# A change to a kernel

A Trainium2 kernel in raw Bass for eight cores. Each change is traced through the code before it is run; then its result is given, and at the end why.

## The inputs

From the reference program:

~~~python
D_MODEL = 1024
BATCH = 1
SEQ = 1024
DEPTH = 1
MEM_LEN = 256
HEAD_DIM = 64
POOL_WINDOWS = (2, 4, 8, 16)
POOL_GROUPS = len(POOL_WINDOWS)
POOL_WIDTH = D_MODEL // 4
POOL_CH = POOL_WIDTH // POOL_GROUPS
SB_WIDTH = D_MODEL // 2
SB_HEADS = SB_WIDTH // HEAD_DIM
MEM_HEADS = 4
MEM_WIDTH = D_MODEL // 4
MEM_HEAD_DIM = MEM_WIDTH // MEM_HEADS
MIX_WIDTH = POOL_WIDTH + SB_WIDTH + MEM_WIDTH
IN_SPLITS = (POOL_WIDTH, POOL_WIDTH, SB_WIDTH, SB_WIDTH, SB_WIDTH, SB_WIDTH, MEM_WIDTH, MEM_WIDTH)
IN_WIDTH = sum(IN_SPLITS)
Q_BLOCK = 128
EPS = 1e-6
DEPTH_2 = 2
N_A = DEPTH_2 // 2
N_B = DEPTH_2 - N_A
CONV_CH = D_MODEL
CONV_W = 3
N_HEADS = D_MODEL // HEAD_DIM
N_KV_HEADS = 4
GROUP = N_HEADS // N_KV_HEADS
WINDOW = 128
BLOCK = 128
ROT_DIM = HEAD_DIM // 4
ROPE_THETA = 500000.0
NEG_INF = -1e30
_drawn_inputs = setup_inputs
def setup_inputs(seed=0):
    out = dict(first_inputs(seed))
    for name, value in second_inputs(seed + 1).items():
        if name != "x":
            out[name + "_2"] = value
    return out
def setup_inputs(seed=0):
    import zlib
    import numpy as np
    out = dict(_drawn_inputs(seed))
    spreads = {}
    factors = {'norm_g': 3.92,
     'mem_norm_g': 8.0,
     'q_norm_g': 8.0,
     'k_norm_g': 8.0,
     'ln_a_2': 2.787,
     'ln_kv_2': 8.0,
     'k_norm_2': 8.0,
     'ln_b_2': 8.0,
     'q_norm_2': 8.0,
     'sinks_2': 64.0}
    for name, (base, spread) in spreads.items():
        noise = np.random.default_rng([zlib.crc32(name.encode()), seed]).standard_normal(out[name].shape)
        drawn = base * np.exp(spread * noise) if base else spread * noise
        out[name] = __import__('jax').numpy.asarray(drawn.astype(out[name].dtype))
    for name, factor in factors.items():
        out[name] = (out[name] * factor).astype(out[name].dtype)
    return out
~~~

## The kernel

This version passes the check below. Parts that the changes do not touch are left out, as marked.

~~~python
import numpy as np
import concourse.bass as bass
from concourse import mybir
from contextlib import ExitStack
F32 = mybir.dt.float32
F32R = mybir.dt.float32r
U32 = mybir.dt.uint32
ACT = mybir.ActivationFunctionType
ALU = mybir.AluOpType
AX = mybir.AxisListType.X
CORES = 8
P = 128
D = 1024
KC = D // P
S = 1024
HALF = 512
OWN = S // CORES
# ... lines 18 to 20 left out
T0 = S - W
WU = W + 16
U0 = S - WU
M = 256
EPS = 1e-6
PAIRS = 4
BLOCKS = S // P
UNITS = 4 * PAIRS
# ... lines 29 to 35 left out
B_K, B_Q, B_V = (0, 7, 12, 17), (1, 8, 13, 18), (2, 10, 15, 20)
# ... lines 37 to 58 left out
IN_ORDER = B_V + (B_K[0], B_Q[0]) + STAGE1 + tuple(range(B_OUT1, B_K2))
assert sorted(IN_ORDER) == list(range(B_K2))
def slot_of(b):
    if b in B_V:
        return B_V.index(b)
# ... lines 64 to 70 left out
for _n, _b in enumerate(IN_ORDER):
    _same = [a for a in IN_ORDER[:_n] if SLOT[a] == SLOT[_b]]
    SLOT_TURN[_b] = 1 + sum(a not in B_V for a in _same)
    SLOT_LAST[_b] = _same[-1] if _same else None
PLAIN = B_V + tuple(range(B_MEM, B_MEM + 4)) + tuple(range(B_OUT1, B_OUT1 + KC))
# ... lines 76 to 103 left out
for _p in range(PAIRS):
    BLOCK_USE.update({B_K[_p]: f"k{_p}1", B_Q[_p]: f"q{_p}", B_V[_p]: "v7", B_SG[_p]: f"sg{_p}"})
# ... lines 106 to 117 left out
V_G1, V_GM, V_GA, V_GKV, V_GB, V_CONV, V_PS, V_QG, V_KG, V_QG2, V_KG2, V_SINK, V_EPS, V_END = (
# ... lines 119 to 135 left out
def key_blocks(u):
    half = unit(u)[2]
    return [(c, 4 * (1 - half) + c // P - first_col(u) // P) for c in range(first_col(u), HALF, P)]
# ... lines 139 to 142 left out
def build(nc, xT, memT, wall, poolw, consts, vecs, gainq, cnt, win, rope, ropeq, out):
    ctx = ExitStack()
    with ctx:
# ... lines 146 to 148 left out
        xh, xl = at("xh", 0, [KC, S], F32R), at("xl", 32, [KC, S], F32R)
        xv, xw = at("xv", 0, [KC, S], F32), at("xw", 32, [KC, S], F32)
        whi, wraw, wlo, whf, raw = [], [], [], [], []
        values = []
        for name, kb, n in (("a", 64, EARLY), ("b", 112, LATE - EARLY), ("c", 145, 2), ("e", 164.25, 2)):
            split = at(f"weights_{name}", kb, [n, 2, KC, P], F32R)
            block_in = at(f"weights_in_{name}", kb, [n, 2, KC, P], F32)
            if name == "a":
                values = [split[:, :, 0], split[:, :, 1], block_in[:, :, 1], split.bitcast(F32)[:, :, 0]]
# ... lines 158 to 163 left out
        xin = at("xin", 96, [KC, S], F32)
        vst = at("vst", 96, [2 * PAIRS, BLOCKS, P], F32R)
        xs = at("xs", 96, [KC, W], F32)
        rbc, cst = at("rbc", 128, [S], F32), at("cst", 132, [C_END], F32)
        later, never = at("later", 135, [P], F32R), at("never", 135.5, [P], F32R)
        vec = at("vec", 136, [V_END], F32)
# ... lines 170 to 173 left out
        kraw = [at(f"kraw{n}", 139 + 4 * n, [S], F32) for n in range(3)]
# ... lines 175 to 177 left out
        mq = at("mq", 156, [2, 2, HALF], F32)
# ... lines 179 to 184 left out
        h_y, h_sel = at("h_y", 186.5, [PAIRS, 2], F32), at("h_sel", 186.5625, [16], F32)
        h_low, h_all = at("h_low", 147, [2 * PAIRS, 64], F32), at("h_all", 149, [2 * PAIRS, 64], F32)
# ... lines 187 to 192 left out
        vtok = at("vtok", 187, [BLOCKS, HALF], F32)
        vback = [at(f"vback{n}", kb, [4, HALF], F32) for n, kb in enumerate((143, 156))]
        acc = at("acc", 182.5, [S], F32)
        xsq = [at(f"xsq{n}", 156 + 4 * n, [S], F32) for n in range(2)]
        pw = xw[:, 6:8, 2 * M:2 * M + P]
        mt = [[xw[:, 2 * i + h, 0:2 * M].rearrange("p (a b) -> p a b", a=2) for h in range(2)] for i in range(MQBLOCKS)]
        mp = [xv[:, a, 0:HALF].rearrange("p (a b) -> p a b", a=4) for a in (2, 3, 4)]
# ... lines 200 to 213 left out
        wnr, identr = xh[:, 0, BAND:2 * BAND], xh[:, 1, BAND:BAND + P]
# ... lines 215 to 220 left out
        probs = [at(f"probs{n}", D2 + 12 + 4 * n, [2, HALF], F32) for n in range(2)]
# ... lines 222 to 228 left out
        ps = ctx.enter_context(nc.psum_tensor("ps", [P, 8, HALF], F32))
# ... lines 230 to 233 left out
        eps = vec[:, V_EPS:V_EPS + 1]
        sems = {}
        def sig(name):
            if name not in sems:
                sems[name] = ctx.enter_context(nc.semaphore(name))
            return sems[name]
# ... lines 240 to 246 left out
            marks[s] += 1
            assert marks[s] == marked(name)[1], name
            return sig(s), 1
        def wait(eng, name, v):
            if v > 0:
                eng.wait_ge(sig(name), v)
        def ready(eng, use):
            eng.wait_ge(sig(f"bank_ready{BANK[use]}"), TURN[use])
        def freed(ins, use):
            ins.then_inc(sig(f"bank_free{BANK[use]}"), 1)
        def bank(use, cols=slice(0, HALF), rows=slice(None)):
            return ps[rows, BANK[use], cols]
        def chain_of(eng, name):
            n = [0]
            def link(ins):
                n[0] += 1
                ins.then_inc(sig(name), 1)
                eng.wait_ge(sig(name), n[0])
            return link
        def block_used(eng, b):
            ready(eng, BLOCK_USE[b])
        def weight_hi(eng, copy, b):
            s = SLOT[b]
            eng.wait_ge(sig(f"w_in{s}"), 16 * SLOT_TURN[b])
            copy(whi[s][:, :, :], wraw[s][:, :, :]).then_inc(sig(f"w_hi{s}"), 1)
        block = ctx.enter_context(nc.Block())
        def emptied(eng, use):
            eng.wait_ge(sig(f"bank_free{BANK[use]}"), TURN[use])
        @block.sync
        def _(sy):
            def weights(b):
                if SLOT_LAST[b] is not None:
                    block_used(sy, SLOT_LAST[b])
                if b in (B_OUT1 + EARLY, B_OUT1 + EARLY + 1):
                    sy.wait_ge(sig("av_done"), 8 * (b - B_OUT1 - EARLY + 3))
                sy.dma_start(wraw[SLOT[b]][:, :, :].rearrange("p k m -> p (k m)"), wall[b])\
                    .then_inc(sig(f"w_in{SLOT[b]}"), 16)
            def pair(b):
                n, s = PAIRED.index(b), PAIR_SLOT[b]
                if n >= 8:
                    ready(sy, PAIR_USE[PAIRED[n - 8]])
                elif s < LATE:
                    block_used(sy, [a for a in IN_ORDER if SLOT[a] == s][-1])
                else:
                    sy.wait_ge(sig("cy_lo"), KC)
# ... lines 292 to 299 stand in the diff
                                 wall[B_V[p]][:, 2 * P * q:2 * P * q + 2 * P]).then_inc(sig(f"v_in{q}"), 16)
            def values_back(n):
                j = 2 * n
                dst = vback[n // 2][:, j % 4:j % 4 + 2, :]
                sy.wait_ge(sig("v_out"), j + 2)
                for a, z in ((1, 113), (113, P)):
                    sy.dma_start(dst[a:z], vtok[a - 1:z - 1, j:j + 2, :]).then_inc(sig(f"v_back{n}"), 16)
                if n:
                    sy.dma_start(dst[0:1], vtok[P - 1:P, j - 1:j + 1, :]).then_inc(sig(f"v_back{n}"), 16)
# ... lines 309 to 316 stand in the diff
            tokens(3)
            value_weights(2)
            tokens(4)
            tokens(5)
            value_weights(3)
            tokens(6)
            tokens(7)
            sy.dma_start(cst[:, :], consts[:, 0:C_END]).then_inc(sig("const_in"), 16)
            weights(B_K[0])
            weights(B_Q[0])
            sy.dma_start(pcnt[:, :, :], cnt).then_inc(sig("cnt_in"), 16)
            for n in range(3):
                values_back(n)
            for b in STAGE1[0:2]:
                weights(b)
            values_back(3)
            for n in range(4):
                sy.wait_ge(sig(f"v_back{n}"), 48)
            for h in range(2):
                sy.dma_start(mx[:, 4 * h:4 * h + 4, :], memT[:, 4 * h:4 * h + 4, :]).then_inc(sig(f"mem_in{h}"), 16)
            for b in STAGE1[2:17]:
                weights(b)
            sy.wait_ge(sig("pw_zero"), 1)
            for g in range(4):
                own = rows_of(g % 2)
                sy.dma_start(pw[own, g // 2, own], poolw[g]).then_inc(sig("pw_in"), 16)
            for b in STAGE1[17:]:
                weights(b)
            ready(sy, "hb")
            sy.wait_ge(sig("av_done"), 8 * 2)
            sy.dma_start(xs[:, :, :], xT[:, :, T0:]).then_inc(sig("xs_in"), 16)
            weights(B_OUT1)
            weights(B_OUT1 + 4)
            weights(B_OUT1 + 1)
            weights(B_OUT1 + 2)
            weights(B_OUT1 + 3)
            for b in range(B_OUT1 + 5, SPLIT):
                weights(b)
            sy.wait_ge(sig("cy_lo"), KC)
            sy.dma_start(rt[:, :, :], rope).then_inc(sig("rope_in"), 16)
            sy.dma_start(wn[:, :], win).then_inc(sig("win_in"), 16)
            sy.dma_start(qtab[:, 0:2 * ROT], ropeq).then_inc(sig("qtab_in"), 16)
            sy.dma_start(qtab[:, 2 * ROT:], gainq).then_inc(sig("qtab_in"), 16)
            for b in PAIRED:
                pair(b)
            for n in range(4):
                cols = slice(2 * P * n, 2 * P * n + 2 * P)
                sy.wait_ge(sig("out_ready"), n + 1)
                sy.dma_start(out[:, cols], x2t[:, cols]).then_inc(sig("out_done"), 16)
            sy.wait_ge(sig("out_done"), 16 * 4)
        @block.gpsimd
        def _(pool):
            link = chain_of(pool, "pool_chain")
            def weight_lo(b):
                s = SLOT[b]
                pool.wait_ge(sig(f"w_hi{s}"), HALVES_TURN[b])
                pool.tensor_tensor(wlo[s][:, :, :], wraw[s][:, :, :], whf[s][:, :, :],
                                   ALU.subtract).then_inc(sig(f"w_lo{s}"), 1)
# ... lines 375 to 394 left out
            def halo_gate():
                pool.wait_ge(sig("halo_y"), 1)
                gated(1 + PAIRS)
                first = ybuf[:, 2:2 + PAIRS, 0:CONV_HALO]
# ... lines 399 to 401 left out
            def window_mean(c, rows, sums):
                u = pu[rows, c, 16:]
                link(pool.tensor_tensor(sums[rows, 16:], sums[rows, 16:], pcnt[rows, c, :], ALU.mult))
                link(pool.tensor_tensor(u, sums[rows, 16:], u, ALU.subtract))
# ... lines 406 to 434 left out
            pool.memset(vback[0][0:1, 0, :], 0.0).then_inc(sig("v_first"), 1)
# ... lines 436 to 500 left out
        def _(sc):
            link = chain_of(sc, "act_chain")
            def copy_hi(b):
                weight_hi(sc, lambda o, i: sc.activation(o, i, ACT.Copy), b)
            def norm(dst, src, scale, done):
                link(sc.activation(dst, src, ACT.Ln, bias=eps, scale=scale))
                sc.activation(dst, dst, ACT.Exp, scale=-0.5).then_inc(sig(done), 1)
            def betas(u):
                c0 = first_col(u)
                sc.wait_ge(sig("z_ready"), u + 1)
                for h in range(2):
                    z = ps[:, Z_BANK + h, c0:]
                    sc.activation(z, z, ACT.Sigmoid, scale=-0.125).then_inc(sig("beta_ready"), 1)
            def weights_hi(u, h):
# ... lines 515 to 517 left out
                sc.activation(split_a[h][:, c0 // P:, 0, :], ps[:, TURN_BANK, c0:].rearrange("p (b q) -> p b q", q=P),
                              ACT.Copy).then_inc(sig("a_hi"), 1)
            def output_low(n):
                sc.wait_ge(sig("av_done"), 4 * (n + 1))
                wait(sc, "y_done", n)
                sc.activation(ylow[0:64, :, :], ps[64:128, VALUE_BANK, :].rearrange("d (h s q) -> d h s q", h=2, s=2)[:, :, 0],
                              ACT.Copy).then_inc(sig("y_low"), 1)
            def halo_betas(g, part):
                use, rows = f"h{g}{part}", slice(32 * g, 32 * g + 8)
                keys = slice(0, HALF) if part == "a" else slice(HALF, 3 * 256)
# ... lines 528 to 530 left out
                freed(sc.activation(h_m[rows, keys], z, ACT.Sigmoid, scale=-0.125), use)
# ... lines 532 to 535 left out
            def halo_hi():
                for use, first, count in (("ht0", 0, 4), ("ht1", 4, 2)):
                    ready(sc, use)
                    src, dst = halo_view(use, first, count)
                    sc.activation(dst(0), src, ACT.Copy).then_inc(sig("halo_a_hi"), 1)
            def halo_low():
                for n, use in enumerate(("ha", "hb")):
                    ready(sc, use)
                    sc.activation(h_low[0:32, 4 * n:4 * n + 4, :],
                                  bank(use, slice(0, HALF), slice(0, 32)).rearrange("r (n s d) -> r n s d", s=2, d=64)[:, :, 1],
                                  ACT.Copy).then_inc(sig("halo_low"), 1)
# ... lines 547 to 552 left out
            def memory_split(k):
# ... lines 554 to 559 left out
                sc.activation(mx[:, k, :], mx[:, k, :], ACT.Copy, scale=vec[:, V_GM + k:V_GM + k + 1])\
                    .then_inc(sig("mem_scaled"), 1)
            def memory_query_square(c):
                emptied(sc, f"mq{c}")
                sc.activation(mqr[:, c, :], ybuf[:, 6 + c, :], ACT.Square).then_inc(*mark(f"mq_sq{c}"))
            def memory_norms():
                sc.preload_act_table_set("natural_log_exp_and_others")
                for c in range(2):
                    ready(sc, f"qs{c}")
                    freed(sc.activation(mqr[:, c, :], bank(f"qs{c}", slice(0, W)), ACT.Ln, bias=eps, scale=1.0 / 64), f"qs{c}")
                ready(sc, "mtok")
                freed(sc.activation(rmt[:, :, :].rearrange("p a b -> p (a b)"), bank("mtok", slice(0, 4)), ACT.Ln, bias=eps,
                                    scale=1.0 / D), "mtok")
                sc.wait_ge(*marked("mk_sum"))
                link(sc.activation(mkr[:, :, :], mkr[:, :, :], ACT.Ln, scale=1.0 / 64))
                for use in ("qs0", "qs1", "mtok"):
                    emptied(sc, use)
                sc.activation(mqr, mqr, ACT.Exp, scale=-0.5).then_inc(*mark("mq_r"))
                sc.activation(rmt[:, :, :], rmt[:, :, :], ACT.Exp, scale=-0.5).then_inc(*mark("mv_r"))
                sc.activation(mkr[:, :, :], mkr[:, :, :], ACT.Exp, scale=-0.5).then_inc(*mark("mk_r"))
            def memory_key_square():
                sc.wait_ge(*marked("mk_raw"))
                sc.activation(mkr[:, :, :], km[:, :, :], ACT.Square).then_inc(*mark("mk_sq"))
            def memory_values_in():
                ready(sc, "mvturn")
                sc.wait_ge(*marked("mv_r"))
                for m in range(2):
                    ins = sc.activation(mvs[:, m, :], bank("mvturn", slice(M * m, M * m + M)), ACT.Copy,
                                        scale=rmt[:, m, 0:1])
                freed(ins, "mvturn")
                emptied(sc, "mvturn")
                sc.sem_inc(*mark("mv_in"))
            def memory_exp(i):
                for h in range(2):
                    sc.wait_ge(sig("m_max"), 2 * i + h + 1)
                    for g in range(2):
                        ins = sc.activation(mt[i][h][:, g, :], bank(f"S{i}{'ab'[h]}", slice(M * g, M * g + M)), ACT.Exp,
                                            bias=msm[:, i, 0, h, g:g + 1], accum_out=msm[:, i, 1, h, g:g + 1])
                    freed(ins, f"S{i}{'ab'[h]}")
            def memory_probs(g):
                ready(sc, f"T{g}")
                if g >= 3:
                    ready(sc, f"A{g - 3}")
                freed(sc.activation(mp[g % 3].rearrange("p a b -> p (a b)"), bank(f"T{g}"), ACT.Copy), f"T{g}")
            def value_weights_hi(q):
# ... lines 605 to 610 stand in the diff
                    .then_inc(sig("xh_hi"), 1)
            def tokens_square(k):
                if k >= 3:
                    sc.wait_ge(sig("sq_used"), k - 2)
                sc.activation(acc[:, :] if k == 0 else xsq[k % 2][:, :], xin[:, k, :], ACT.Square)\
                    .then_inc(sig("sq_ready"), 1)
            def values_out(j):
                ready(sc, f"v{j}")
                sc.activation(vtok[:, j, :], bank(f"v{j}"), ACT.Copy, scale=rtok[:, j, 0:1]).then_inc(sig("v_out"), 1)
            def values_hi(j):
                sc.wait_ge(sig("v_step"), j + 1)
                sc.activation(vst[:, :, j, 0:64], bank(f"v{j}").rearrange("p (n d) -> p n d", d=64),
                              ACT.Copy).then_inc(sig("v_hi"), 1)
            def token_norm(a):
                cols = slice(HALF * a, HALF * a + HALF)
                ready(sc, f"xnorm{a}")
                freed(sc.activation(rbc[:, cols], bank(f"xnorm{a}"), ACT.Ln, bias=eps, scale=1.0 / D), f"xnorm{a}")
                emptied(sc, f"xnorm{a}")
# ... lines 629 to 638 stand in the diff
            copy_hi(B_K[0])
            copy_hi(B_Q[0])
            ready(sc, "vtok")
            flat_r = rtok[:, :, :].rearrange("p j n -> p (j n)")
            freed(sc.activation(flat_r, bank("vtok", slice(0, 2 * BLOCKS)), ACT.Ln, bias=eps, scale=1.0 / D), "vtok")
            emptied(sc, "vtok")
            sc.activation(flat_r, flat_r, ACT.Exp, scale=-0.5).then_inc(sig("rtok_ready"), 1)
            sc.wait_ge(sig("rtok_ready"), 1)
            for j in range(6):
                values_out(j)
            values_hi(0)
            values_hi(1)
            values_out(6)
            for j in range(2, 6):
                values_hi(j)
            values_out(7)
            token_norm(0)
            token_norm(1)
            copy_hi(B_K[1])
            values_hi(6)
            copy_hi(B_Q[1])
            values_hi(7)
            betas(0)
            def beside(u, at):
                if (u, at) == (0, 0):
                    memory_split(0)
                    memory_split(1)
                if (u, at) == (0, 1):
                    memory_split(2)
                    memory_split(3)
                if (u, at) == (0, 2):
                    memory_split(4)
                    memory_split(5)
                    memory_split(6)
                    memory_split(7)
                if (u, at) == (2, 0):
                    copy_hi(B_K[2])
                if (u, at) == (2, 2):
                    copy_hi(B_Q[2])
                if (u, at) == (3, 0):
                    memory_key_square()
                if (u, at) == (3, 1):
                    halo_betas(0, "a")
                if (u, at) == (3, 2):
                    halo_betas(0, "b")
# ... lines 684 to 758 left out
            for c in range(KC):
                x1 = bank(f"o{c}", slice(0, W))
                sc.wait_ge(sig("x1_done"), c + 1)
                sc.activation(xl[:, c, X_H1_HI:X_H1_HI + W], x1, ACT.Copy, scale=vec[:, V_GA + c:V_GA + c + 1])
                sc.activation(xs[:, c, :], x1, ACT.Copy).then_inc(sig("x1_kept"), 1)
# ... lines 764 to 769 left out
            link(sc.activation(rbc[:, 0:W], bank("rnorm1", slice(0, W)), ACT.Ln, bias=eps, scale=1.0 / D))
            ins = sc.activation(rbc[:, 0:W], rbc[:, 0:W], ACT.Exp, scale=-0.5)
            freed(ins, "rnorm1")
            for c in range(KC):
# ... lines 774 to 778 left out
                sc.activation(xh[:, c, X_Y:X_Y + BAND], cy[:, c % 2], ACT.Copy).then_inc(sig("cy_hi"), 1)
            sc.preload_act_table_set("natural_log_exp_and_others")
            for c in range(KC):
# ... lines 782 to 784 left out
                sc.activation(h2[:, c, :], xs[:, c, CONV_HALO:], ACT.Copy, scale=vec[:, V_GKV + c:V_GKV + c + 1])\
# ... lines 786 to 788 left out
                sc.activation(h3[:, c, :], xs[:, c, W - OWN:], ACT.Copy, scale=vec[:, V_GB + c:V_GB + c + 1])\
                    .then_inc(sig("h3_done"), 1)
            ready(sc, "rnorm2")
            link(sc.activation(rbc[:, 0:BAND], bank("rnorm2", slice(0, BAND)), ACT.Ln, bias=eps, scale=1.0 / D))
            freed(sc.activation(rbc[:, 0:BAND], rbc[:, 0:BAND], ACT.Exp, scale=-0.5), "rnorm2")
            ready(sc, "rtok")
            freed(sc.activation(rown[:, :], bank("rtok", slice(0, 1)), ACT.Ln, bias=eps, scale=1.0 / D), "rtok")
            sc.wait_ge(sig(f"bank_free{BANK['rtok']}"), TURN["rtok"])
            sc.activation(rown[:, :], rown[:, :], ACT.Exp, scale=-0.5).then_inc(*mark("r_own"))
# ... lines 798 to 800 left out
            def own_read(dst, use):
                ready(sc, use)
                freed(sc.activation(dst, bank(use, slice(0, 2 * P)), ACT.Copy, scale=rown[:, 0:1]), use)
# ... lines 804 to 812 left out
            def query_norm(n):
                r = qnorm[:, KC * n:KC * n + KC]
                sc.wait_ge(*marked(f"q2_sum{n}"))
                link(sc.activation(r, r, ACT.Ln, bias=eps, scale=1.0 / 64))
                sc.activation(r, r, ACT.Exp, scale=-0.5).then_inc(*mark(f"q2_r{n}"))
            def query_in(n):
                ready(sc, f"qr{n}")
                freed(sc.activation(q2[:, 4 * n:4 * n + 4, :], bank(f"qr{n}").rearrange("p (c t) -> p c t", c=4), ACT.Copy),
# ... lines 821 to 830 left out
            link(sc.activation(flat(kt[:, :, :]), bank("kn"), ACT.Ln, bias=eps, scale=1.0 / 64))
            sc.activation(flat(kt[:, :, :]), flat(kt[:, :, :]), ACT.Exp, scale=-0.5).then_inc(*mark("k2_r"))
# ... lines 833 to 837 left out
            for h in range(2):
                own, oth = rows_of(h), rows_of(1 - h)
                ins = sc.activation(kd[oth, h:4:2, :], k2[own, :, :], ACT.Copy)
# ... lines 841 to 856 left out
            def band_copy(g):
# ... lines 858 to 860 left out
                freed(sc.activation(probs[g % 2][:, 0, :], bank(f"t{g}"), ACT.Copy), f"t{g}")
# ... lines 862 to 869 left out
            for h in range(2):
                ins = sc.activation(vs2[:, :, :, 64 * h:64 * h + 64].rearrange("p g b d -> p b g d"),
                                    bank("vturn").rearrange("p (b g d) -> p b g d", b=2, g=4), ACT.Copy)
# ... lines 873 to 890 left out
        def _(ve):
            link = chain_of(ve, "dve_chain")
            def weight_lo(b):
                s = SLOT[b]
                ve.wait_ge(sig(f"w_hi{s}"), HALVES_TURN[b])
                ve.tensor_tensor(wlo[s][:, :, :], wraw[s][:, :, :], whf[s][:, :, :], ALU.subtract)\
# ... lines 897 to 906 left out
            def halves(a):
                return slice(HALF * a, HALF * a + HALF)
            def products(u):
                c0 = first_col(u)
                for h in range(2):
# ... lines 912 to 919 left out
                    ve.tensor_tensor_scan(mq[:, u % 2, h, c0:][:, ::-1], z, cst[:, c0:HALF], start, ALU.mult, ALU.bypass)\
                        .then_inc(sig("product"), 1)
            def weights_low(u, h):
                c0 = first_col(u)
                ve.wait_ge(sig("a_hi"), 2 * u + h + 1)
                ve.tensor_tensor(split_a[h][:, c0 // P:, 1, :], ps[:, TURN_BANK, c0:].rearrange("p (b q) -> p b q", q=P),
                                 split_a[h].bitcast(F32)[:, c0 // P:, 0, :], ALU.subtract).then_inc(sig("a_split"), 1)
# ... lines 927 to 936 left out
            def key_read(p, a):
# ... lines 938 to 940 left out
                scaled(kraw[p % 3][:, halves(a)], f"k{p}{a}", rbc[:, halves(a)], HALF)
# ... lines 942 to 963 left out
            def halo_lo():
                for n, (use, first, count) in enumerate((("ht0", 0, 4), ("ht1", 4, 2))):
                    ve.wait_ge(sig("halo_a_hi"), n + 1)
                    t = bank(use, slice(0, P * count)).rearrange("p (b r) -> p b r", r=P)[:, :, 0:64]
                    part = [t_[:, first:first + count, s, :].rearrange("p b (g e) -> p b g e", g=2)
                            for t_, s in ((h_split, 1), (h_split.bitcast(F32), 0))]
                    freed(ve.tensor_tensor(part[0], t.rearrange("p b (g e) -> p b g e", g=2)[:, :, :, 0:8], part[1],
                                           ALU.subtract), use)
            def halo_sum():
                for n, use in enumerate(("ha", "hb")):
                    ve.wait_ge(sig("halo_low"), n + 1)
                    freed(ve.tensor_tensor(h_all[0:32, 4 * n:4 * n + 4, :],
                                           bank(use, slice(0, HALF), slice(0, 32))
# ... lines 977 to 1009 left out
                ve.sem_inc(*mark("mk_sum"))
            def memory_query_norm(c):
                ve.wait_ge(*marked("mq_r"))
                link(ve.scalar_tensor_tensor(ybuf[:, 6 + c, :], ybuf[:, 6 + c, :], vec[:, V_QG:V_QG + 1],
                                             mqr[:, c, :], ALU.mult, ALU.mult))
                ve.sem_inc(*mark(f"mq_norm{c}"))
            def memory_key_norm():
                ve.wait_ge(*marked("mk_r"))
                ve.scalar_tensor_tensor(km[:, :, :], km[:, :, :], vec[:, V_KG:V_KG + 1], mkr[:, :, :], ALU.mult, ALU.mult)\
                    .then_inc(*mark("mk_norm"))
            def pool_out(c):
                ready(ve, f"pm{c}")
                ve.wait_ge(sig("gate_done"), GATE_ORDER.index(c) + 1)
                ins = ve.scalar_tensor_tensor(ybuf[:, c, :], bank(f"pm{c}", slice(0, W)), vec[:, V_PS + c:V_PS + c + 1],
                                              ybuf[:, c, :], ALU.mult, ALU.mult)
                freed(ins, f"pm{c}")
            def memory_max(i):
                for h in range(2):
                    use = f"S{i}{'ab'[h]}"
                    ready(ve, use)
                    ve.tensor_reduce(msm[:, i, 0, h, :], bank(use).rearrange("p (a b) -> p a b", a=2), AX, ALU.max,
                                     negate=True).then_inc(sig("m_max"), 1)
            def memory_den(i):
                for h in range(2):
                    is_in(f"S{i}{'ab'[h]}")
                ve.reciprocal(msm[:, i, 2, :, :].rearrange("p a b -> p (a b)"),
                              msm[:, i, 1, :, :].rearrange("p a b -> p (a b)")).then_inc(sig("m_den"), 1)
            def memory_probs(g):
                ready(ve, f"T{g}")
                if g >= 3:
                    ready(ve, f"A{g - 3}")
                freed(ve.tensor_copy(mp[g % 3].rearrange("p a b -> p (a b)"), bank(f"T{g}")), f"T{g}")
            def memory_out(g):
                c, qb = divmod(g, MQBLOCKS)
                cols = (slice(W - OWN, W), slice(CONV_HALO, W - OWN), slice(0, CONV_HALO))[qb]
                n = cols.stop - cols.start
                ready(ve, f"A{g}")
                ve.wait_ge(sig("gate_done"), GATE_ORDER.index(6 + c) + 1)
                for h in range(2):
                    y = ybuf[rows_of(h), 6 + c, cols]
                    ins = ve.tensor_tensor(y, bank(f"A{g}", slice(P * h, P * h + n), rows_of(h)), y, ALU.mult)
                freed(ins, f"A{g}")
                if qb == MQBLOCKS - 1:
                    for a in range(MQBLOCKS):
                        is_in(f"A{g - a}")
# ... lines 1055 to 1067 stand in the diff
                    ve.wait_ge(sig("sq_used"), k - 1)
                ve.tensor_tensor(acc[:, :], acc[:, :], xsq[k % 2][:, :], ALU.add).then_inc(sig("sq_used"), 1)
            def values_step(j):
                y = bank(f"v{j}")
                if j == 0:
                    ve.wait_ge(sig("v_first"), 1)
                ve.wait_ge(sig(f"v_back{j // 2}"), 48)
                ve.wait_ge(sig("v_out"), j + 1)
                ve.scalar_tensor_tensor(y, y, rtok[:, j, 1:2], vback[j // 4][:, j % 4, :], ALU.mult, ALU.add).then_inc(sig("v_step"), 1)
            def values_lo(j):
                ve.wait_ge(sig("v_hi"), j + 1)
# ... lines 1079 to 1090 stand in the diff
            ve.wait_ge(sig("const_in"), 16)
            ve.tensor_copy(later[:, :], late)
            ve.tensor_copy(behind[:, 0, :], ones)
            ve.tensor_tensor(h_sel[0:32, :], ident[0:32, 0:16], ident[0:32, 16:32], ALU.add)
            ve.tensor_scalar(behind[:, 1, :], ident, 0.0, None, ALU.mult)
            ve.tensor_scalar(never[:, :], ident, -1e30, None, ALU.mult).then_inc(*mark("late_ready"))
            ve.tensor_scalar(hkey[:, :], ident, 0.0, None, ALU.mult).then_inc(sig("hkey_zero"), 1)
            ve.wait_ge(sig("hkey_zero"), 1)
            for r in (0, 32):
                ins = ve.tensor_copy(hkey[:, r:r + 8].rearrange("p (n t) -> p n t", t=CONV_HALO),
                                     late[:, P - CONV_HALO:].unsqueeze(1).broadcast_to((P, 4, CONV_HALO)))
            ins.then_inc(*mark("halo_key"))
            link(ve.tensor_scalar(vec[:, V_QG:V_QG + 1], vec[:, V_QG:V_QG + 1], 0.125, None, ALU.mult))
            link(ve.tensor_scalar(vec[:, V_QG2:V_QG2 + 1], vec[:, V_QG2:V_QG2 + 1], 0.125, None, ALU.mult))
            ve.sem_inc(*mark("acc_done"))
            ve.wait_ge(sig("hq_zero"), 2)
            ve.wait_ge(sig("rtok_ready"), 1)
            ve.tensor_scalar(rtok[:, 0:7, 1], rtok[:, 0:7, 0], -1.0, None, ALU.mult)
            link(ve.scalar_tensor_tensor(rtok[:, 7, 1:2], late[:, P - 1:], rtok[:, 7, 0:1], rtok[:, 7, 0:1], ALU.mult,
                                         ALU.subtract))
            values_step(0)
            for j in range(1, 6):
                values_step(j)
                values_lo(j - 1)
            values_lo(5)
            ve.wait_ge(sig("r_ready"), 1)
            key_read(0, 0)
            values_step(6)
            values_step(7)
            values_lo(6)
            values_lo(7)
            ve.wait_ge(sig("r_ready"), 2)
            key_read(0, 1)
            query_read(0)
            products(0)
            key_read(1, 0)
            def beside(u, at):
                if (u, at) == (0, 3):
                    key_read(1, 1)
                if (u, at) == (1, 1):
                    query_read(1)
                if (u, at) == (2, 0):
                    memory_key_read(0)
                if (u, at) == (2, 1):
                    memory_key_read(1)
# ... lines 1136 to 1234 left out
            for c in range(KC):
# ... lines 1236 to 1239 left out
                ve.scalar_tensor_tensor(xl[:, c, X_H1_LO:X_H1_LO + W], x1, vec[:, V_GA + c:V_GA + c + 1],
                                        xl.bitcast(F32)[:, c, X_H1_HI:X_H1_HI + W], ALU.mult, ALU.subtract)\
# ... lines 1242 to 1248 left out
            for c in range(KC):
                w = [vec[:, V_CONV + 3 * c + t:V_CONV + 3 * c + t + 1] for t in range(3)]
# ... lines 1251 to 1270 left out
                ve.tensor_tensor(xl[:, c, X_Y:X_Y + BAND], y, xh.bitcast(F32)[:, c, X_Y:X_Y + BAND], ALU.subtract)\
# ... lines 1272 to 1289 left out
            link(ve.tensor_scalar(nsink[:, :].rearrange("p (g h n) -> p g h n", g=4, h=2),
                                  vec[:, V_SINK:V_SINK + 16].rearrange("p (g n h) -> p g h n", g=4, n=2), -1.0, None,
# ... lines 1292 to 1304 left out
            ins = ve.scalar_tensor_tensor(k2[:, :, :], k2[:, :, :], vec[:, V_KG2:V_KG2 + 1], kt[:, :, :],
# ... lines 1306 to 1347 left out
            def sink_max(g):
# ... lines 1349 to 1355 left out
                ve.tensor_tensor(m[:, 2, :], m[:, 0, :], nsink[:, 4 * g:4 * g + 4], ALU.subtract)\
# ... lines 1357 to 1402 left out
        def _(pe):
# ... lines 1404 to 1424 left out
            def window(a, z):
                return (lambda k: xh[:, k, a:z]), (lambda k: xl[:, k, a:z])
# ... lines 1427 to 1429 left out
            def scores(u):
                p, q, half = unit(u)
                c0 = first_col(u)
                first = 0 if half else HALF
# ... lines 1434 to 1440 left out
                for h in range(2):
                    own = rows_of(h)
                    ins = pe.matmul(ps[:, Z_BANK + h, c0:], qraw[p % 3][own, own_queries(u)],
                                    kraw[p % 3][own, first:first + HALF - c0], start=True, stop=half == 1,
                                    skip_group_check=True)
                if half == 0:
                    for h in range(2):
                        ins = pe.matmul(ps[:, Z_BANK + h, HALF - P:], later[:, :], never[:, :], start=False, stop=True,
                                        skip_group_check=True)
                ins.then_inc(sig("z_ready"), 1)
            def turn(u, h):
# ... lines 1452 to 1456 left out
                for c in range(c0, HALF, P):
                    ins = pe.transpose(ps[:, TURN_BANK, c:c + P], mq[:, u % 2, h, c:c + P], ident)
                ins.then_inc(sig("a_turned"), 1)
            def attend(u, h):
# ... lines 1461 to 1469 left out
                for n, (c, j) in enumerate(key_blocks(u)):
                    ins = pe.matmul(ps[:, VALUE_BANK, 2 * P * h:2 * P * h + 2 * P], vst[:, 2 * p + h, j, :],
                                    split_a[h][:, c // P, :, :].rearrange("p s q -> p (s q)"),
                                    start=(half + h + n == 0), stop=(half == 1 and c == HALF - P), skip_group_check=True)
# ... lines 1474 to 1478 left out
            def halo_scores(g, part):
                use = f"h{g}{part}"
                open_bank(use)
                keys = slice(0, HALF) if part == "a" else slice(HALF, 3 * 256)
                dst = bank(use, slice(0, keys.stop - keys.start))
                if part == "a":
# ... lines 1485 to 1487 left out
                for n in range(2):
                    ins = pe.matmul(dst, hq[n][:, :], kraw[(2 * g + n) % 3][:, keys], start=(n == 0),
                                    stop=(n == 1 and part == "a"), skip_group_check=True)
                if part == "b":
# ... lines 1492 to 1502 left out
            def halo_values(n):
# ... lines 1504 to 1508 left out
                for j in range(BLOCKS):
                    a = (h_split[:, j, :, :] if j < 6 else behind[:, :, :]).rearrange("p s e -> p (s e)")
                    a = a if j < 6 else a[:, P - 16:P + 16]
                    ins = pe.matmul(bank(use, slice(0, HALF), slice(0, 32)), a, vst[:, 4 * n:4 * n + 4, j, :],
                                    start=(j == 0), stop=(j == BLOCKS - 1))
                filled(ins, use)
            def halo_own():
# ... lines 1516 to 1518 left out
                for p in range(PAIRS):
# ... lines 1520 to 1548 left out
            def memory_scores(i):
                pe.wait_ge(*marked("mk_norm"))
                uses = (f"S{i}a", f"S{i}b")
# ... lines 1552 to 1585 left out
            def keys(p, a, first=0, last=KC):
                project(B_K[p], f"k{p}{a}", *window(HALF * a, HALF * a + HALF), first, last)
            def own(b, use, first=0, last=KC, a=T0):
                project(b, use, *window(a, S), first, last)
# ... lines 1590 to 1603 left out
            def out1(c, first=0, last=KC):
                b, use = B_OUT1 + c, f"o{c}"
                s = SLOT[b]
                for n in range(first, last):
# ... lines 1608 to 1611 left out
                    if c == 0:
                        if k < 2:
                            emptied(pe, f"pm{k}")
                        elif k < 2 + PAIRS:
# ... lines 1616 to 1712 left out
                    halo_values(1)
                if here == (11, 3):
                    memory_scores(1)
                    own(B_PV[1], "pv1", 0, 3, U0)
                if here == (12, 1):
                    own(B_PV[1], "pv1", 3, 8, U0)
                if here == (12, 2):
                    halo_own()
                    memory_turn(0)
                    memory_scores(2)
                if here == (12, 3):
                    memory_turn(1)
                    own(B_MG[0], "mg0", 0, 5)
                if here == (13, 1):
                    own(B_MG[0], "mg0", 5)
                if here == (13, 2):
                    memory_turn(2)
                    own(B_MG[1], "mg1", 0, 5)
                if here == (13, 3):
                    own(B_MG[1], "mg1", 5)
                    memory_turn(3)
                    memory_values(0)
                    memory_values(1)
                if here == (14, 1):
                    own(B_SG[3], "sg3", 0, 6)
                if here == (14, 2):
                    own(B_SG[3], "sg3", 6)
                    memory_turn(4)
                    memory_turn(5)
                    memory_values(2)
                if here == (14, 3):
                    own(B_PG[0], "pg0", 0, 6)
                if here == (15, 1):
                    own(B_PG[0], "pg0", 6)
                    own(B_PG[1], "pg1", 0, 3)
                if here == (15, 2):
                    own(B_PG[1], "pg1", 3)
                    memory_values(3)
                if here == (15, 3):
                    memory_values(4)
                    memory_values(5)
                    pool_mix(0)
            def value_steps(j, use, part, k, start=False, stop=False):
                x, w = ((xh, 0), (xl, 0), (xh, 1))[part]
# ... lines 1757 to 1768 stand in the diff
            pe.wait_ge(sig("const_in"), 16)
            pe.wait_ge(sig("sq_used"), KC - 1)
            for j in range(BLOCKS):
                ins = pe.matmul(bank("vtok", slice(2 * j, 2 * j + 2)), acc[:, P * j:P * j + P], ones[:, 0:2],
                                start=(j == 0), stop=True, skip_group_check=True)
            filled(ins, "vtok")
            for j in (6, 7):
                open_bank(f"v{j}")
                for k in range(KC):
                    for part in range(3):
                        ins = value_steps(j, f"v{j}", part, k, k + part == 0, (k, part) == (KC - 1, 2))
                filled(ins, f"v{j}")
            for a in range(2):
                both(f"xnorm{a}", ones, acc[:, HALF * a:HALF * a + HALF], HALF)
            keys(0, 0)
            keys(0, 1)
            own(B_Q[0], "q0")
            keys(1, 0, 0, 2)
            scores(0)
            keys(1, 0, 2)
            keys(1, 1, 0, 2)
            for u in range(UNITS):
                turn(u, 0)
                if u + 1 < UNITS:
                    scores(u + 1)
                beside(u, 1)
                turn(u, 1)
                beside(u, 2)
                attend(u, 0)
                beside(u, 3)
                attend(u, 1)
            early = 4
            pe.wait_ge(sig("halo_mixed"), 1)
            pe.wait_ge(sig("product"), 2 * UNITS)
            out1(0, 0, early)
            pool_mix(1)
            out1(1, 0, early)
            pe.wait_ge(sig("a_split"), 2 * UNITS)
            out1(2, 0, early)
            pe.wait_ge(sig("y_done"), 2 * PAIRS)
            out1(3, 0, early)
            for c in range(4):
                out1(c, early, KC)
            for c in range(4, KC):
                out1(c)
            for c in range(KC):
                for m in range(4):
                    off = CONV_HALO * (m // 2)
                    b, use = B_CONV + 4 * c + m, f"c{c}{m}"
                    project(b, use, *parts(xl, X_H1_HI + off, X_H1_LO + off, W - off),
# ... lines 1819 to 1822 left out
            for c in range(KC):
                project(B_OUT2 + c, f"p{c}", lambda k: xh[:, k, X_Y:X_Y + BAND], lambda k: xl[:, k, X_Y:X_Y + BAND],
# ... lines 1825 to 1834 left out
            def own_pair(b, use, tokens, first=0, last=KC, gated=False):
                s, adds = PAIR_SLOT[b], use[0] == "f"
                for k in range(first, last):
# ... lines 1838 to 1843 left out
                    ins = pe.matmul(bank(use, slice(0, 2 * P)), tokens[:, k, :], raw[s][:, :, k, :],
# ... lines 1845 to 1921 left out
            both("kn", blkones, kt[:, :, :].rearrange("p a b -> p (a b)"), HALF)
            own_pair(B_Q2 + 2, "bq1", h3)
            pe.wait_ge(*marked("k2_norm"))
            both("kt", perm, k2[:, :, :].rearrange("p a b -> p (a b)"), HALF)
# ... lines 1926 to 1967 left out
def _core_tables(core):
# ... lines 1969 to 1985 left out
    turn = np.concatenate([np.cos(ang), np.cos(ang), -np.sin(ang), np.sin(ang)])[:, own].T
    return cnt, win, rope, turn.astype(np.float32)
# ... lines 1988 to 1992 left out
def kernel(**inputs):
# ... lines 1994 to 2000 left out
    wall = np.concatenate([w_in[order[:3]], _blocks(a["w_mem_kv"][0]), w_in[order[3:]], _blocks(a["w_out"][0]), conv,
                           _blocks(a["w_out_a_2"][0]), _blocks(a["w_kv_2"]), _blocks(a["w_in_b_2"][0]),
                           _blocks(a["w_out_b_2"][0])])
    assert wall.shape == (NBLK, P, D)
# ... lines 2005 to 2013 left out
    xp = np.concatenate([np.zeros((S - OWN, D), np.float32), a["x"][0]])
    shared = {"in_mem": a["mem"][0].T.reshape(KC, P, M).transpose(1, 0, 2), "in_w": wall,
# ... lines 2016 to 2019 left out
    for core in range(CORES):
        cnt, win, rope, turn = _core_tables(core)
        x = xp[OWN * core:OWN * core + S]
        maps.append({"in_x": np.ascontiguousarray(x.T.reshape(KC, P, S).transpose(1, 0, 2)), **shared,
                     "in_cnt": cnt, "in_win": win, "in_rope": rope, "in_rope_q": np.ascontiguousarray(turn)})
# ... lines 2025 to 2031 left out
~~~

## The check

Each version is built for the chip and then run in the instruction-level simulator with its race detector on. The run must end, and the outputs must be finite and agree with the reference within bounds. A version can fail by a data race, a semaphore race, a deadlock, NaN or inf, wrong values, a read of memory that it has not written, or a refusal by the build. The simulator fills memory that was never written with NaN and refuses most reads of bytes that still belong to an earlier tile.

## Change 1, to the kernel above

~~~diff
--- before.py
+++ after.py
@@ -292,8 +292,11 @@
                 for m in range(2):
                     sy.dma_start(raw[s][:, m, :, :].rearrange("p k m -> p (k m)"), wall[b + m])\
                         .then_inc(sig(f"pair_in{s}"), 16)
-            def tokens(k):
-                sy.dma_start(xin[:, k, :], xT[:, k, :]).then_inc(sig(f"x_in{k}"), 16)
+            def tokens(k, part=slice(0, S)):
+                sy.dma_start(xin[:, k, part], xT[:, k, part]).then_inc(sig(f"x_in{k}"), 16)
+            def first_weights(k):
+                for p in range(PAIRS):
+                    sy.dma_start(values[2][:, p, k, :], wall[B_V[p]][:, P * k:P * k + P]).then_inc(sig(f"v_first{k}"), 16)
             def value_weights(q):
                 for p in range(PAIRS):
                     sy.dma_start(values[2][:, p, 2 * q:2 * q + 2, :].rearrange("p k m -> p (k m)"),
@@ -309,8 +312,10 @@
                 else:
                     sy.dma_start(dst[0:1, 1:2], vtok[P - 1:P, 0:1, :]).then_inc(sig(f"v_back{n}"), 16)
             sy.dma_start(vec[:, :], vecs).then_inc(sig("vec_in"), 16)
-            tokens(0)
-            value_weights(0)
+            tokens(0, slice(0, HALF))
+            first_weights(0)
+            tokens(0, slice(HALF, S))
+            first_weights(1)
             tokens(1)
             value_weights(1)
             tokens(2)
@@ -605,6 +610,13 @@
                 ks = slice(2 * q, 2 * q + 2)
                 sc.wait_ge(sig(f"v_in{q}"), 16 * PAIRS)
                 sc.activation(values[0][:, :, ks, :], values[2][:, :, ks, :], ACT.Copy).then_inc(sig("wv_hi"), 1)
+            def first_weights_hi(k):
+                sc.wait_ge(sig(f"v_first{k}"), 16 * PAIRS)
+                sc.activation(values[0][:, :, k, :], values[2][:, :, k, :], ACT.Copy).then_inc(sig("wv_hi"), 1)
+            def first_tokens_hi(a):
+                part = slice(HALF * a, HALF * a + HALF)
+                sc.wait_ge(sig("x_in0"), 32 if a else 16)
+                sc.activation(xh[:, 0, part], xin[:, 0, part], ACT.Copy, scale=vec[:, V_G1:V_G1 + 1]).then_inc(sig("xh_hi"), 1)
             def tokens_hi(k):
                 sc.wait_ge(sig(f"x_in{k}"), 16)
                 sc.activation(xh[:, k, :], xin[:, k, :], ACT.Copy, scale=vec[:, V_G1 + k:V_G1 + k + 1])\
@@ -629,10 +641,13 @@
                 sc.activation(rbc[:, cols], rbc[:, cols], ACT.Exp, scale=-0.5).then_inc(sig("r_ready"), 1)
             sc.preload_act_table_set("natural_log_exp_and_others")
             sc.wait_ge(sig("vec_in"), 16)
+            first_tokens_hi(0)
+            first_weights_hi(0)
+            first_tokens_hi(1)
+            first_weights_hi(1)
             for k in range(KC):
-                tokens_hi(k)
-                if k == 0:
-                    value_weights_hi(0)
+                if k:
+                    tokens_hi(k)
                 tokens_square(k)
                 if k % 2 and k < KC - 1:
                     value_weights_hi(k // 2 + 1)
@@ -1055,13 +1070,17 @@
                     ve.sem_inc(sig("m_mixed"), 1)
             def value_weights_lo(q):
                 ks = slice(2 * q, 2 * q + 2)
-                ve.wait_ge(sig("wv_hi"), q + 1)
+                ve.wait_ge(sig("wv_hi"), q + 2)
                 ve.tensor_tensor(values[1][:, :, ks, :], values[2][:, :, ks, :], values[3][:, :, ks, :], ALU.subtract)\
                     .then_inc(sig("wv_lo"), 1)
-            def tokens_lo(k):
-                ve.wait_ge(sig("xh_hi"), k + 1)
-                ve.scalar_tensor_tensor(xl[:, k, :], xin[:, k, :], vec[:, V_G1 + k:V_G1 + k + 1], xh.bitcast(F32)[:, k, :],
-                                        ALU.mult, ALU.subtract).then_inc(sig("xh_lo"), 1)
+            def first_weights_lo(k):
+                ve.wait_ge(sig("wv_hi"), k + 1)
+                ve.tensor_tensor(values[1][:, :, k, :], values[2][:, :, k, :], values[3][:, :, k, :], ALU.subtract)\
+                    .then_inc(sig("wv_lo"), 1)
+            def tokens_lo(k, part=slice(0, S), turn=0):
+                ve.wait_ge(sig("xh_hi"), turn or k + 2)
+                ve.scalar_tensor_tensor(xl[:, k, part], xin[:, k, part], vec[:, V_G1 + k:V_G1 + k + 1],
+                                        xh.bitcast(F32)[:, k, part], ALU.mult, ALU.subtract).then_inc(sig("xh_lo"), 1)
             def tokens_sum(k):
                 ve.wait_ge(sig("sq_ready"), k + 1)
                 if k >= 2:
@@ -1079,12 +1098,13 @@
                 freed(ve.tensor_tensor(vst[:, :, j, 64:128], bank(f"v{j}").rearrange("p (n d) -> p n d", d=64),
                                        vst.bitcast(F32)[:, :, j, 0:64], ALU.subtract), f"v{j}")
             ve.wait_ge(sig("vec_in"), 16)
-            for k in range(KC):
+            tokens_lo(0, slice(0, HALF), 1)
+            first_weights_lo(0)
+            tokens_lo(0, slice(HALF, S), 2)
+            first_weights_lo(1)
+            for k in range(1, KC):
                 tokens_lo(k)
-                if k == 0:
-                    value_weights_lo(0)
-                else:
-                    tokens_sum(k)
+                tokens_sum(k)
                 if k % 2 and k < KC - 1:
                     value_weights_lo(k // 2 + 1)
             ve.wait_ge(sig("sq_used"), KC - 1)
@@ -1757,12 +1777,15 @@
                 return pe.matmul(bank(use), x[:, k, P * j:P * j + P], values[w][:, :, k, :], start=start, stop=stop)
             for k in range(KC):
                 for part in range(3):
+                    weights_turn = k + 1 if k < 2 else k // 2 + 2
                     if part == 0:
-                        pe.wait_ge(sig("wv_hi"), k // 2 + 1)
-                        pe.wait_ge(sig("xh_hi"), k + 1)
+                        pe.wait_ge(sig("wv_hi"), weights_turn)
+                        pe.wait_ge(sig("xh_hi"), k + 2 if k else 1)
                     else:
-                        pe.wait_ge(*((sig("xh_lo"), k + 1) if part == 1 else (sig("wv_lo"), k // 2 + 1)))
+                        pe.wait_ge(*((sig("xh_lo"), k + 2 if k else 1) if part == 1 else (sig("wv_lo"), weights_turn)))
                     for j in range(6):
+                        if k == 0 and j == 4 and part < 2:
+                            pe.wait_ge(sig(("xh_hi", "xh_lo")[part]), 2)
                         ins = value_steps(j, f"v{j}", part, k, k + part == 0, (k, part) == (KC - 1, 2))
                         if (k, part) == (KC - 1, 2):
                             filled(ins, f"v{j}")
~~~

### Trace

1. The diff, hunk by hunk.
 - Sync helpers: `tokens` gains a column range `part` and still increments `x_in{k}` by 16. The new `first_weights(k)` issues four DMAs of `[128,128]` into `values[2][:, p, k, :]`, on semaphore `v_first{k}`.
 - Sync order: `tokens(0)` and `value_weights(0)` become the first half of token chunk 0, `first_weights(0)`, the second half, `first_weights(1)`.
 - Scalar helpers: `first_weights_hi` increments `wv_hi`; `first_tokens_hi` waits on `x_in0` and increments `xh_hi`.
 - Scalar order: the four new calls come before the loop, and `tokens_hi` is skipped for k = 0.
 - Vector helpers: the thresholds on `wv_hi` and `xh_hi` move up by one, and `first_weights_lo` and a partial `tokens_lo` are added.
 - Vector order: the loop starts at 1, after four calls.
 - Tensor: `weights_turn`, new thresholds, and an extra wait at j = 4 for k = 0.

2. Bytes of the new weight DMAs. `values[2]` is `block_in[:, :, 1]`, so it has shape [128, EARLY, 8, 128]. The destination `values[2][:, p, k, :]` is [128,128], and the source `wall[B_V[p]][:, P * k:P * k + P]` is columns 0..127 for k = 0 and 128..255 for k = 1. Together they cover the columns that `value_weights(0)` loaded, since 2 * P * 0 .. 2 * P is 0..255. Both are in legal memories for a DMA from the sync queue. Does any chunk go missing? k = 0 and 1 come from `first_weights`, and k = 2..7 from `value_weights(1)` to `(3)`, all of which remain issued. Coverage is complete.

3. Does `v_first0` collide with the existing `v_first`? `sig` keys by the full string. The pool's memset increments `"v_first"`, and the DMAs increment `"v_first0"` and `"v_first1"`. These are three separate semaphores. `first_weights_hi(k)` waits for `16 * PAIRS` = 64, which is the full sum of its four DMAs of 16, so it cannot pass on a partial mixture.

4. `wv_hi` count. Scalar increments: `first_weights_hi(0)` gives 1, `first_weights_hi(1)` gives 2, `value_weights_hi(1)` after k = 1 gives 3, `(2)` after k = 3 gives 4, `(3)` after k = 5 gives 5. Vector waits: `first_weights_lo(k)` on 1 and 2, `value_weights_lo(q)` on `q + 2` = 3, 4, 5. Tensor: `weights_turn` is 1, 2, 3, 3, 4, 4, 5, 5 for k = 0..7. `wv_lo` follows the same order on the vector engine, reaching 5. Every threshold names the producer of the chunk read.

5. `xh_hi` and `xh_lo` counts. Scalar: halves give 1 and 2, then `tokens_hi(k)` gives k + 2, ending at 9. Vector: turns 1 and 2, then `turn or k + 2` = 3 for k = 1, 6 for k = 4, 9 for k = 7. `xh_lo` climbs alike. Tensor for k = 0: part 0 waits `xh_hi` 1 and reads j = 0..3, columns 0..511; at j = 4 it waits for 2 before columns 512..767. Part 1 does the same with `xh_lo`. Part 2 reads `xh` again with both halves already waited for, and waits `wv_lo` 1. For k = 7 the wait is 9. These close. Whether an omitted line also waits on these counts is not printed.

6. Does the order of engines deadlock? Scalar needs only `vec_in`, `x_in0`, `v_first0` and `v_first1` before its loop, all issued by sync without any wait in between. Vector follows scalar in the same sequence: half, weights, half, weights. `tokens_square(k)` for k = 3 waits `sq_used` 1, produced by `tokens_sum(1)`, which is still called first in the loop. No cycle appears.

7. The in-place low parts: `values[1]` is `split[:, :, 1]`, at the same address as `values[2]`. `first_weights_lo(k)` reads and writes the same [128, 4, 128] elements for its own k only, after `wv_hi` k + 1, so the scalar read of those bytes is complete. Its two tensor inputs both start at partition 0, so the quadrant hazard on two SBUF inputs does not arise.

8. `x_in0`. The sync queue issues `tokens(0, slice(0, HALF))`, then four weight DMAs, then `tokens(0, slice(HALF, S))`. Both token DMAs run `.then_inc(sig(f"x_in{k}"), 16)` with k = 0, so the same semaphore receives 16 + 16. Nothing between them waits for the first to land. The reader is `sc.wait_ge(sig("x_in0"), 32 if a else 16)`: 16 for the first half, 32 for the second.

9. Is 16 on `x_in0` a proof that the first half landed? The Trainium skill's DMA page says that a DMA raises its semaphore through up to 16 engines that finish independently, and that completion is not FIFO per issuing queue. It warns that with two DMAs in flight on one semaphore a wait can pass before the earlier has fully landed, since early completions of the later one fill the count. Here both transfers are [128, 512] over 128 partitions, so each spreads over 16 engines. An engine that finishes its shares of both contributes 2, and a count of 16 can be reached with some engine still owing bytes of columns 0..511. The increments of either DMA can therefore meet the wait at 16.

10. Could an earlier wait of the scalar engine close this? Before `first_tokens_hi(0)` it waits only for `vec_in` 16, which orders the vector table alone. `first_weights_hi(0)`, with its wait for the `v_first0` total, comes only afterwards. So the activation reading `xin[:, 0, 0:512]` rests on the ambiguous wait alone. The second half's wait for 32 is a full sum and is sound.

11. Among the other DMA semaphores in the printed code: `v_back{n}` is waited for at 48, its whole sum; `w_in{s}` is waited for per turn, but `weights(b)` first calls `block_used` for the slot's last block; `mem_in{h}` and `x_in{k}` for k ≥ 1 have one DMA each. None of these closes the case of `x_in0`.

12. Weighing. Coverage of bytes, the shifted counts, names and progress all close. The one fault is the wait for 16 on `x_in0` while two unordered DMAs increment it. The stale read of `xin` that could follow is only possible on some schedules, whereas the ambiguous wait stands in the program on every schedule and comes at the scalar engine's first token read. The forecast is that the check reports a semaphore race there.

Verdict before the run: it fails with a semaphore race (chance of passing: 5 in 100).

### Result

The version failed with a semaphore race.

~~~text
SemaphoreRace: Activation (I-642) waits for semaphore $101 x_in0 >= 16, which can be met by SP (I-144) (incremented it to 16) and also by SP (I-149) (incremented it to 32): on hardware the wait may pass after either.
~~~

## Trying a fix

Step 9 found this fault: I-642 is `first_tokens_hi(0)` waiting for 16 on `x_in0`, and SP's I-144 and I-149 are the two half loads, which raise it to 16 and 32. Each half needs its own semaphore, waited for at its full 16.

~~~diff
--- before.py
+++ after.py
@@ -293,6 +293,6 @@
                     sy.dma_start(raw[s][:, m, :, :].rearrange("p k m -> p (k m)"), wall[b + m])\
                         .then_inc(sig(f"pair_in{s}"), 16)
-            def tokens(k, part=slice(0, S)):
-                sy.dma_start(xin[:, k, part], xT[:, k, part]).then_inc(sig(f"x_in{k}"), 16)
+            def tokens(k, part=slice(0, S), name="x_in"):
+                sy.dma_start(xin[:, k, part], xT[:, k, part]).then_inc(sig(f"{name}{k}"), 16)
             def first_weights(k):
                 for p in range(PAIRS):
@@ -315,5 +315,5 @@
             tokens(0, slice(0, HALF))
             first_weights(0)
-            tokens(0, slice(HALF, S))
+            tokens(0, slice(HALF, S), "x_late")
             first_weights(1)
             tokens(1)
@@ -616,5 +616,5 @@
             def first_tokens_hi(a):
                 part = slice(HALF * a, HALF * a + HALF)
-                sc.wait_ge(sig("x_in0"), 32 if a else 16)
+                sc.wait_ge(sig("x_late0" if a else "x_in0"), 16)
                 sc.activation(xh[:, 0, part], xin[:, 0, part], ACT.Copy, scale=vec[:, V_G1:V_G1 + 1]).then_inc(sig("xh_hi"), 1)
             def tokens_hi(k):
~~~

With the patch `x_in0` and `x_late0` each have one DMA of 16, so either wait proves its own half. `tokens_square(0)` reads both halves on the scalar engine after both waits. One more semaphore is allocated, which likely fits. The remaining risk is a left-out line that waits on `x_in0`, `xh_hi` or `wv_hi` by its old count; every printed wait agrees with the new counts. Chance of passing: 88 in 100.

The patched version passed the check.

The run confirms that `x_in0` and `x_late0`, with one DMA of 16 each, end the race, and that no left-out wait breaks the check; the patched version was not run on a chip. The patch cures the fault. It adds no wait and keeps both half loads and the split of the first weights, at the price of one more semaphore. The printed code shows no other place to mend.

## Why change 1 failed

The deciding rule is on the Trainium skill's DMA page: a DMA's count is built from up to 16 engines that finish separately, so a later DMA's early increments can fill the count meant for an earlier one. A chip can be harmed by a stale read of `xin[:, 0, 0:512]`. The page reports such reads on trn2; this kernel was not run on one. Before the change, `x_in0` had one DMA.

The trace in hindsight. The forecast was right. Step 9 decided it, with step 8 laying out the two increments and step 10 excluding another ordering wait; all three hold.

Step 5 left open whether an omitted line also waits on the `xh_hi` counts. The patched version keeps those counts, and it passes. Step 11's remark on `w_in{s}` leans on `block_used`, whose bank table is partly left out. The run of the patched version showed no second fault.

To carry over. When one DMA is split into two on the same semaphore, check whether any wait uses the first part's partial count while the second may already be in flight; if so, give each part its own semaphore, wait for the full sum of both, or issue the second part only after the first part's full count has been waited for.
